# A change to a kernel

A Trainium2 kernel in Tile. Each change is traced through the code before it is run; then its result is given, and at the end why.

## The inputs

From the reference program:

~~~python
D_MODEL = 2048
BATCH = 1
SEQ = 512
DEPTH = 1
DEC_BATCH = 8
DEC_SEQ = 4
PAST_LEN = 512
PAGE_SIZE = 128
MIX = D_MODEL
GLA_HEADS = 4
GLA_WIDTH = MIX // 2
GLA_DV = GLA_WIDTH // GLA_HEADS
GLA_DK = GLA_DV // 2
GLA_RANK = 16
GLA_TAU = 16.0
GLA_CHUNK = 16
NSA_HEADS = 8
NSA_KV = 2
NSA_REP = NSA_HEADS // NSA_KV
NSA_HD = (MIX - GLA_WIDTH) // NSA_HEADS
CMP_LEN = 32
CMP_STRIDE = 16
SLC_LEN = 64
N_SELECT = 16
WINDOW = 512
WIN_BLOCK = 128
SLC_QBLOCK_TOKENS = 128
D_FF = ((8 * D_MODEL // 3 + 127) // 128) * 128
CONV_W = 3
PLE_DIM = 256
EPS = 1e-6
NEG = -1e30
FORCED = 1e6
IN_SIZES = (GLA_HEADS * GLA_DK, GLA_HEADS * GLA_DK, GLA_WIDTH, GLA_WIDTH, GLA_RANK,
            NSA_HEADS * NSA_HD,
            NSA_KV * NSA_HD, NSA_KV * NSA_HD, NSA_KV * NSA_HD,
            NSA_KV * NSA_HD, NSA_KV * NSA_HD, NSA_KV * NSA_HD,
            3 * NSA_HEADS)
N_IN = sum(IN_SIZES)
kernel_name = "hymba_gla_nsa_convffn_ple_step"
_first_inputs = setup_inputs
~~~

## The kernel

This version passes the check below. Parts that the changes do not touch are left out, as marked.

~~~python
from contextlib import ExitStack
import numpy as np
import concourse.bass as bass
import concourse.tile as tile
from concourse import mybir
F32 = mybir.dt.float32
F32R = mybir.dt.float32r
I32 = mybir.dt.int32
U8 = mybir.dt.uint8
AF = mybir.ActivationFunctionType
ALU = mybir.AluOpType
AX = mybir.AxisListType
D = 2048
KD = 16
SEQ = 512
DB = 8
DS = 4
FF = 5504
NFF = 43
EPS = 1e-6
# ... lines 21 to 26 stand in the diff
_o = 0
for _n, _w in (("ag", 16), ("fg", 16), ("yg", 16), ("bg", 16), ("ba", 4), ("gn", 2), ("cb", 43), ("cw", 129)):
    VEC[_n] = _o
    _o += _w
NVEC = _o
# ... lines 32 to 37 left out
CN = {}
# ... lines 39 to 41 left out
    CN[_n] = _o
    _o += _w
NCN = _o
def shape_constants():
# ... lines 46 to 56 left out
    cn = np.zeros((128, NCN), np.float32)
# ... lines 58 to 60 left out
    for qt in range(4):
# ... lines 62 to 64 left out
    g, bi, i = p // 64, (p // 32) % 2, p % 32
# ... lines 66 to 78 left out
def trunk(ctx, tc, I, O, stop=None, tap=None):
    nc = tc.nc
    tap = tap or (lambda name, ap: None)
    PSUM = bass.MemoryType.PSUM
    def pool(name, side, bufs=1):
        st = ctx.enter_context(ExitStack())
        p = st.enter_context(tc.tile_pool(name=name, bufs=bufs, side=side, reuse_waits="tile"))
        return p, st
    const = ctx.enter_context(tc.tile_pool(name="const", bufs=1, side="left"))
# ... lines 88 to 90 left out
    def main_ps():
        return mp.tile([128, G, 512], F32, tag="mp", bufs=2, name="mp")
    def side_ps():
        return sp.tile([128, 512], F32, tag="sp", bufs=4, name="sp")
    cn = const.tile([128, NCN], F32, name="cn")
    vec = const.tile([128, NVEC], F32, name="vec")
    ones = const.tile([128, 128], F32, name="ones")
    idx = const.tile([128, 32], I32, name="idx")
    ident = cn[:, CN["ident"]:CN["ident"] + 128]
    def v1(name, i):
        o = VEC[name] + i
        return vec[:, o:o + 1]
    def weights(parts):
        res = []
        for src, kn in parts:
            raw = wp.tile([128, 8, 128], F32, tag="raw", bufs=4, name="raw")
            nc.sync.dma_start(raw[:, :kn, :], src)
            for s in range(0, kn, 4):
                m = min(4, kn - s)
                wh = wp.tile([128, 4, 128], F32R, tag="wh", bufs=5, name="wh")
                wl = wp.tile([128, 4, 128], F32R, tag="wl", bufs=5, name="wl")
                nc.scalar.copy(wh[:, :m], raw[:, s:s + m])
                nc.vector.tensor_sub(wl[:, :m], raw[:, s:s + m], wh[:, :m].bitcast(F32))
                res += [(wh[:, i], wl[:, i]) for i in range(m)]
        return res
    def product(pp, ws, xs):
        n = len(ws)
        for k, ((wh, wl), (xh, xl)) in enumerate(zip(ws, xs)):
            for w, x, first, last in ((wh, xh, k == 0, False), (wh, xl, False, False), (wl, xh, False, k == n - 1)):
                for g in range(G):
                    nc.tensor.matmul(pp[:, g, :GN], w, x[:, g], start=first, stop=last)
    def wsrc(name, n, k0=0, k1=16):
        a = I[name]
        return [(a[n, k // 8], 8) for k in range(k0, k1, 8)]
    def rms_rows(pl, acc, n, out, tag, bufs):
# ... lines 126 to 132 left out
        nc.scalar.activation(out, out, AF.Exp, scale=-0.5)
        nc.scalar.activation(t, out, AF.Square)
        fl = lambda a: a.rearrange("p g n -> p (g n)")
        nc.vector.scalar_tensor_tensor(fl(t), fl(t), -0.5, fl(v), op0=ALU.mult, op1=ALU.mult)
        nc.vector.scalar_tensor_tensor(fl(out), fl(t), 1.5, fl(out), op0=ALU.add, op1=ALU.mult)
    xp, xp_s = pool("xn", "left")
    op_, op_s = pool("ogla", "right")
    xs_, xs_s = pool("xs", "right")
    xn = []
# ... lines 142 to 162 stand in the diff
            nc.scalar.activation(acc, xf[k], AF.Square)
            continue
        s = xs_.tile([128, G, GN], F32, tag="sq", bufs=2, name="sq")
        nc.scalar.activation(s, xf[k], AF.Square)
        nc.vector.tensor_add(acc, acc, s)
    rms_rows(xs_, acc, D, R1, "rr", 2)
# ... lines 169 to 171 left out
    gp, gp_s = pool("gla", "right")
    cgt = gp.tile([128, NCG], F32, name="cgt")
    nc.gpsimd.dma_start(cgt, I["cg"])
    wa2 = gp.tile([16, 512], F32, name="wa2")
    nc.gpsimd.dma_start(wa2, I["wa2"])
    gaT = gp.tile([16, G, GN], F32, name="gaT")
    gsig = gp.tile([56, G, GN], F32, tag="t", bufs=8, name="gsig")
    gtok = const.tile([128, 4, 24], F32, name="gtok")
# ... lines 180 to 186 stand in the diff
    s = side_ps()
    for b in range(4):
        nc.tensor.transpose(s[:, b * 32:b * 32 + 24], gsig[32:56, b // 2, (b % 2) * 128:(b % 2) * 128 + 128],
                            ident[32:56, 32:56])
    nc.vector.tensor_copy(gtok, s[:, :128].rearrange("p (b c) -> p b c", b=4)[:, :, :24])
# ... lines 192 to 197 left out
    for pr in range(4):
# ... lines 199 to 201 left out
    for pr in range(4):
        nc.vector.tensor_mul(gm[:, pr], s[:, pr * 32:pr * 32 + 24].rearrange("p (a c) -> p a c", a=3),
                             cn[:, CN["mr"]:CN["mr"] + 8].unsqueeze(1).broadcast_to([128, 3, 8]))
    nc.vector.tensor_reduce(Gs, gm, axis=AX.X, op=ALU.add)
# ... lines 206 to 221 left out
    def T(name, dt=F32):
        return gp.tile([128, G, GN], dt, tag="t", bufs=8, name=name)
# ... lines 224 to 227 left out
    def bc(a, n):
        s_ = list(a.shape)
        return a.broadcast_to(s_[:-1] + [n])
    def blk(t, b):
        return t[:, b // 2, (b % 2) * 128:(b % 2) * 128 + 128]
# ... lines 233 to 265 stand in the diff
            product(pp, weights(wsrc("w_in", ntile)), xn)
            ntile += 1
            z = gp.tile([128, G, GN], F32, tag=f"qk{i}", name="qk")
            if i == 0:
                nc.vector.scalar_tensor_tensor(z, pp[:, :, :GN], 128.0 ** -0.5, R1, op0=ALU.mult, op1=ALU.mult)
# ... lines 271 to 282 left out
        nc.scalar.activation(e, e, AF.Ln, bias=1.0)
# ... lines 284 to 291 left out
        for lo, sc in ((0, -c16), (64, c16)):
# ... lines 293 to 298 left out
        for lo, sc in ((0, -c16), (32, c16)):
# ... lines 300 to 312 left out
        sv = s.rearrange("p (b n) -> p b n", b=4)
# ... lines 314 to 328 left out
        nc.scalar.activation(qB, B, AF.Exp, scale=c16)
# ... lines 330 to 337 left out
        nc.scalar.activation(kl, kl, AF.Exp, scale=c16)
        nc.vector.tensor_mul(kl, kl, k)
        s = side_ps()
        for b in range(4):
            nc.tensor.transpose(s[:, b * 128:b * 128 + 128], blk(kl, b), ident)
        ktok = gp.tile([128, 512], F32, tag="ktok", name="ktok")
        nc.scalar.copy(ktok, s)
# ... lines 345 to 350 stand in the diff
            nc.tensor.matmul(s[:, :256], ktok[:, b * 128:b * 128 + 128], vtok[:, b], start=True, stop=True)
            n_ = gp.tile([128, 256], F32, tag="S", bufs=3, name="S")
            if b == 0:
                nc.vector.tensor_copy(n_, s[:, :256])
# ... lines 355 to 361 stand in the diff
        s = side_ps()
        nc.tensor.transpose(s[:32, :128], smp[:, 0], ident)
        kts = gp.tile([32, 128], F32, tag="kts", name="kts")
        nc.scalar.copy(kts, s[:32, :128])
        oT = []
        for dv in range(2):
# ... lines 368 to 378 left out
        for dv in range(2):
            nc.tensor.matmul(sos[dv][:, :32], vs_t[:, dv * 128:dv * 128 + 128], ATs, start=True, stop=False)
        for b2 in range(4):
# ... lines 382 to 391 left out
            for i in range(2):
                b = 2 * b2 + i
                s = side_ps()
                nc.tensor.matmul(s[:, :256], kdm[:, i], vs_t, start=True, stop=True)
                nc.vector.scalar_tensor_tensor(S0[:, i], S0[:, i], eLs[:, b:b + 1], s[:, :256],
                                               op0=ALU.mult, op1=ALU.add)
# ... lines 398 to 403 stand in the diff
        nc.vector.tensor_add(a0, a0, a1)
        rs = T("rs")
        rms_rows(gp, a0, 256, rs, "t", 8)
        for dv in range(2):
# ... lines 408 to 415 stand in the diff
            tap(f"ogla{h}{dv}", oT[dv])
    gp_s.close()
    if stop == "gla":
        return
    ap, ap_s = pool("nsa", "right")
    kp, kp_s = pool("kvt", "right")
    kT = {}
    rp = {}
    vt = {}
    vn = {}
    for ty, name in enumerate(("cmp_k", "cmp_v", "slc_k", "slc_v", "win_k", "win_v")):
# ... lines 427 to 429 left out
        elif not keep:
            vt[name] = ap.tile([128, 4, 256], F32, name="vt_" + name)
            vn[name] = ap.tile([32, 256], F32, name="vn_" + name)
        for g in range(2):
            pp = main_ps()
            product(pp, weights(wsrc("w_in", ntile)), xn)
# ... lines 436 to 446 left out
            elif not keep:
# ... lines 448 to 455 left out
                nc.scalar.copy(vn[name][:, g * 128:g * 128 + 128], s[:32, :128])
    nq = []
    qs = ap.tile([128, 2, 8, 32], F32, name="qs")
    nc.gpsimd.memset(qs, 0.0)
    for h in range(8):
# ... lines 461 to 467 stand in the diff
        for gr in range(2):
            nc.gpsimd.tensor_copy(qs[:, h // 4, 4 * gr:4 * gr + 4, 4 * r:4 * r + 4],
                                  q[:, gr, PN:].rearrange("p (b t) -> p b t", t=DS))
    xp_s.close()
    if stop == "proj":
        return
    rp_, rp_s = pool("resid", "left")
# ... lines 475 to 485 stand in the diff
    pt = cp.tile([128, 32], I32, name="pt")
    nc.gpsimd.dma_start(pt, I["page_table"].partition_broadcast(128))
    pi = cp.tile([128, 1], I32, name="pi")
    nc.gpsimd.iota(pi, pattern=[[0, 1]], base=0, channel_multiplier=1)
    nc.vector.tensor_scalar(idx, pt, 128, None, op0=ALU.mult)
    nc.vector.tensor_tensor(idx, idx, pi.broadcast_to([128, 32]), op=ALU.add)
    def gather(out, cache, b, pg):
        nc.gpsimd.indirect_dma_start(out=out, out_offset=None, in_=I[cache],
                                     in_offset=bass.IndirectOffsetOnAxis(ap=idx[:, 4 * b + pg:4 * b + pg + 1], axis=0))
    ckp = ap.tile([128, 2, 32], F32, name="ckp")
    cvp = ap.tile([128, 2, 128], F32, name="cvp")
    cks = ap.tile([128, 8, 2, 32], F32, name="cks")
    cvs = ap.tile([128, 2, 2, 128], F32, name="cvs")
    for ci, name in enumerate(("cmp_k", "cmp_v")):
# ... lines 500 to 506 stand in the diff
        nc.gpsimd.memset(hT, 0.0)
        nc.gpsimd.memset(hTp, 0.0)
        def hidden(rows, nb, out):
            s = side_ps()
            sv = s[:, :nb * 64].rearrange("p (c g n) -> p c g n", c=nb, g=2)
            for j in range(32):
                nc.tensor.matmul(sv[:, :, :, :31], w1[j // 8][:, j % 8],
                                 rows[:, :, j // 16:j // 16 + 31, :, j % 16].rearrange("p c n g -> p c g n"),
# ... lines 515 to 527 stand in the diff
            nc.scalar.copy(ckp, s[:, :64].rearrange("p (g n) -> p g n", g=2))
            s = side_ps()
            nc.tensor.matmul(s, w2[:, 0], hT.rearrange("p b g n -> p (b g n)"), start=True, stop=True)
            nc.scalar.copy(cks.rearrange("p b g n -> p (b g n)"), s)
        else:
# ... lines 533 to 541 left out
            nc.vector.tensor_copy(hs.rearrange("p i g q n -> p g i q n")[:, 1], hT[:, :, 1].rearrange("p (q i) n -> p i q n", i=2))
            s = side_ps()
            for bi in range(2):
                for g in range(2):
                    c = (2 * bi + g) * 128
# ... lines 547 to 554 stand in the diff
    tap("cvp", cvp)
    tap("cks", cks)
    tap("cvs", cvs)
    if stop == "cmp":
# ... lines 559 to 565 stand in the diff
    sv = s[:, :128].rearrange("p (q n) -> p q n", q=4)
    for pr in range(4):
        for g in range(2):
            for bi in range(2):
                c = 32 * (2 * g + bi)
                nc.tensor.matmul(sv[c:c + 32, pr, :], qs[:, g, 2 * pr + bi], cks[:, 2 * pr + bi, g],
                                 start=True, stop=True, tile_position=(0, c))
    pc = sa.tile([128, 4, 32], F32, name="pc")
    m4 = small(sa, 4, "m4")
    nc.vector.tensor_reduce(m4, sv[:, :, :31], axis=AX.X, op=ALU.max)
    nc.gpsimd.memset(pc, 0.0)
    nc.vector.tensor_sub(pc[:, :, :31], sv[:, :, :31], m4.unsqueeze(2).broadcast_to([128, 4, 31]))
    nc.scalar.activation(pc[:, :, :31], pc[:, :, :31], AF.Exp)
    s4 = small(sa, 4, "s4")
    nc.vector.tensor_reduce(s4, pc[:, :, :31], axis=AX.X, op=ALU.add)
    nc.vector.reciprocal(s4, s4)
    nc.vector.tensor_mul(s4, s4, Gs[:, :, 0])
    nc.vector.tensor_mul(pc, pc, s4.unsqueeze(2).broadcast_to([128, 4, 32]))
    s = side_ps()
    nc.tensor.transpose(s[:, :128], pc.rearrange("p q n -> p (q n)"), ident)
    pcT = sa.tile([128, 128], F32, name="pcT")
    nc.scalar.copy(pcT, s[:, :128])
    for pr in range(4):
        s = side_ps()
        for g in range(2):
            for bi in range(2):
                c = 32 * (2 * g + bi)
                nc.tensor.matmul(s[c:c + 32, :128], pcT[32 * pr:32 * pr + 31, c:c + 32],
# ... lines 594 to 690 stand in the diff
        nc.vector.tensor_reduce(m8, pc, axis=AX.X, op=ALU.max)
        nc.vector.tensor_sub(pc, pc, m8.unsqueeze(2).broadcast_to([128, 8, 32]))
        nc.scalar.activation(pc, pc, AF.Exp)
        nc.vector.tensor_mul(pc, pc, mk("cmpmul"))
        nc.vector.tensor_reduce(s8, pc, axis=AX.X, op=ALU.add)
        nc.vector.tensor_scalar(s8, s8, 1e-30, None, op0=ALU.max)
        nc.vector.reciprocal(s8, s8)
        nc.vector.tensor_mul(s8, s8, gtok[:, qt, 0:8])
        nc.vector.tensor_mul(pc, pc, s8.unsqueeze(2).broadcast_to([128, 8, 32]))
# ... lines 700 to 747 stand in the diff
        return
    ap_s.close()
    op_s.close()
    x2, x2_s = pool("x2", "right")
    ac, ac_s = pool("acc", "right")
# ... lines 753 to 762 stand in the diff
        nc.scalar.activation(h, t, AF.Copy, scale=v1("fg", n))
        nc.vector.scalar_tensor_tensor(flat(l), flat(t), v1("fg", n), flat(h.bitcast(F32)),
                                       op0=ALU.mult, op1=ALU.subtract)
        xn.append((h, l))
# ... lines 767 to 779 left out
    cvo = fp.tile([128, NFF, 18], F32, name="cvo")
# ... lines 781 to 783 left out
    for pi_, nph in enumerate(PHASES):
        hid = []
        for c in range(c0, c0 + nph):
# ... lines 787 to 812 left out
            hi = fp.tile([128, G, GN], F32R, tag=f"hh{i}", name="hh")
            lo = fp.tile([128, G, GN], F32R, tag=f"hl{i}", name="hl")
            split(hi, lo, u)
            hid.append((hi, lo))
        for n in range(KD):
            pp = main_ps()
# ... lines 819 to 846 stand in the diff
        product(pp, weights([(I["w_proj"][n], 2)]), pT)
        pj = yp.tile([128, G, GN], F32, tag="pj", bufs=2, name="pj")
        nc.scalar.copy(pj, pp[:, :, :GN])
        pp = main_ps()
        product(pp, weights(wsrc("w_gate", n)), xn)
        sg = yp.tile([128, G, GN], F32, tag="sgt", bufs=2, name="sgt")
# ... lines 853 to 874 left out
def tiles(w, k0, k1, kn):
    n = w.shape[1] // 128
    u = (k1 - k0) // kn
    return np.ascontiguousarray(w[k0 * 128:k1 * 128].reshape(u, kn, 128, n, 128).transpose(3, 0, 2, 1, 4))
def w_in_order(w):
    seg = lambda a, n: w[:, a:a + n]
    first = np.zeros((w.shape[0], 128), w.dtype)
    first[:, 0:16] = seg(3072, 16)
# ... lines 883 to 889 stand in the diff
    a = {}
    g = lambda n: np.asarray(x[n])
    a["xT"] = fm((g("x_prompt"), g("x_sample"))).reshape(16, 128, G, GN)
    a["w_in"] = tiles(w_in_order(g("w_in")[0]), 0, 16, 8)
    vec = np.zeros((128, NVEC), np.float32)
# ... lines 895 to 909 left out
    a["w_out"] = tiles(g("w_out")[0], 0, 16, 8)
    a["cmp_w2"] = np.stack([g("cmp_wk2")[0], g("cmp_wv2")[0]], axis=1)
    a["cmp_w1"] = np.stack([g("cmp_wk1")[0], g("cmp_wv1")[0]]).reshape(2, 4, 8, 128, 128).transpose(0, 1, 3, 2, 4)
    a["page_table"] = g("page_table").reshape(32)
# ... lines 914 to 924 stand in the diff
    for i, n in enumerate(PHASES):
        a["w_dn%d" % i] = tiles(g("ffn_w_down")[0], c0, c0 + n, n)[:, 0]
        c0 += n
    a["w_gate"] = tiles(g("ple_w_gate")[0], 0, 16, 8)
# ... lines 929 to 932 left out
OUTS = {
    "gla_p": (4, 128, 256),
    "gla_s": (8, 4, 128, 256),
    "cmp_k": (2, 128, G, GN),
    "cmp_v": (2, 128, G, GN),
    "slc_k": (2, 128, G, GN),
# ... lines 939 to 946 stand in the diff
def unfm(a):
    c = a.shape[0]
    return a[:, :, :PN].reshape(c, SEQ).T, a[:, :, PN:].reshape(c, DB * DS).T
def unpack(r):
    yp, ys = unfm(r["yT"].reshape(D, G, GN))
    p, s = [], []
    for n in ("cmp_k", "cmp_v", "slc_k", "slc_v", "win_k", "win_v"):
# ... lines 954 to 961 stand in the diff
    out = [yp.reshape(1, SEQ, D), ys.reshape(DB, DS, D)] + p
    out += [r["gla_p"].reshape(1, 1, 4, 128, 256), conv[0:2].reshape(1, 1, 2, FF)] + s
    out += [r["gla_s"].reshape(1, DB, 4, 128, 256), conv[2:].reshape(1, DB, 2, FF)]
    return tuple(np.ascontiguousarray(o) for o in out)
def kernel(**inputs):
    import concourse.bacc as bacc
    from concourse.bass_utils import run_bass_kernel_spmd
    nc = bacc.Bacc("TRN2", target_bir_lowering=False, num_devices=1)
    arrays = pack(inputs)
# ... lines 971 to 977 stand in the diff
    return unpack({n: np.asarray(r.results[0]["out_" + n]) for n in OUTS})
~~~

## The check

Each version is built for the chip and then run in the instruction-level simulator with its race detector on. The run must end, and the outputs must be finite and agree with the reference within bounds. A version can fail by a data race, a semaphore race, a deadlock, NaN or inf, wrong values, a read of memory that it has not written, or a refusal by the build. The simulator fills memory that was never written with NaN and refuses most reads of bytes that still belong to an earlier tile. Tile gives a tile its slot at its first write; tiles of one tag take their slots in the order in which the code first writes them, while other ready work may be reordered; a deadlock over slots is found when the kernel is built.

## Change 1, to the kernel above

~~~diff
--- before.py
+++ after.py
@@ -21,6 +21,7 @@
 NEG = -1e30
 G, GN, PN = 2, 272, 256
 GT = G * GN
+FILL = [2]
 PHASES = [7, 6, 6, 6, 6, 6, 6]
 ATT_SCALE = 128.0 ** -0.5
 VEC = {}
@@ -142,21 +143,32 @@
     xf = []
     acc = xs_.tile([128, G, GN], F32, name="acc")
     sq = [None, None]
-    nc.scalar.dma_start(vec, I["vec"])
-    for k in range(KD):
-        t = xs_.tile([128, G, GN], F32, tag="xf", bufs=16, name="xf")
-        nc.scalar.dma_start(t, I["xT"][k])
-        xf.append(t)
+    nc.sync.dma_start(vec, I["vec"])
+    def load_x(k0, k1):
+        for k in range(k0, k1):
+            t = xs_.tile([128, G, GN], F32, tag="xf", bufs=16, name="xf")
+            nc.sync.dma_start(t, I["xT"][k])
+            xf.append(t)
+    def split_x(k0, k1):
+        for k in range(k0, k1):
+            h = xp.tile([128, G, GN], F32R, name=f"xh{k}")
+            l = xp.tile([128, G, GN], F32R, name=f"xl{k}")
+            nc.scalar.activation(h, xf[k], AF.Copy, scale=v1("ag", k))
+            nc.vector.scalar_tensor_tensor(l.rearrange("p g n -> p (g n)"), xf[k].rearrange("p g n -> p (g n)"),
+                                           v1("ag", k), h.bitcast(F32).rearrange("p g n -> p (g n)"),
+                                           op0=ALU.mult, op1=ALU.subtract)
+            xn.append((h, l))
+    w0 = I["w_in"][0]
+    load_x(0, 1)
+    w_first = weights([(w0[0], 8)])
+    split_x(0, 1)
+    load_x(1, 6)
+    split_x(1, 6)
+    w_first += weights([(w0[1], 8)])
+    load_x(6, KD)
+    split_x(6, KD)
     nc.gpsimd.memset(ones, 1.0)
     nc.gpsimd.dma_start(cn, I["cn"])
-    for k in range(KD):
-        h = xp.tile([128, G, GN], F32R, name=f"xh{k}")
-        l = xp.tile([128, G, GN], F32R, name=f"xl{k}")
-        nc.scalar.activation(h, xf[k], AF.Copy, scale=v1("ag", k))
-        nc.vector.scalar_tensor_tensor(l.rearrange("p g n -> p (g n)"), xf[k].rearrange("p g n -> p (g n)"),
-                                       v1("ag", k), h.bitcast(F32).rearrange("p g n -> p (g n)"),
-                                       op0=ALU.mult, op1=ALU.subtract)
-        xn.append((h, l))
     R1 = xp.tile([128, G, GN], F32, name="R1")
     for k in range(KD):
         if k == 0:
@@ -180,7 +192,7 @@
     gtoks = const.tile([32, 24], F32, name="gtoks")
     Gs = const.tile([128, 4, 3], F32, name="Gs")
     pp = main_ps()
-    product(pp, weights(wsrc("w_in", 0)), xn)
+    product(pp, w_first, xn)
     nc.vector.tensor_mul(gaT, pp[0:16, :, :GN], R1[0:16])
     nc.vector.tensor_mul(gsig[32:56], pp[32:56, :, :GN], R1[32:56])
     nc.scalar.activation(gsig[32:56], gsig[32:56], AF.Sigmoid)
@@ -233,33 +245,6 @@
     o_gla = []
     ntile = 1
     for h in range(4):
-        vtok = gp.tile([128, 4, 256], F32, tag="vtok", name="vtok")
-        vs_t = gp.tile([32, 256], F32, tag="vs_t", name="vs_t")
-        for dv in range(2):
-            pp = main_ps()
-            product(pp, weights(wsrc("w_in", ntile)), xn)
-            ntile += 1
-            vT = gp.tile([128, G, GN], F32, tag="vT", bufs=2, name="vT")
-            nc.vector.tensor_mul(vT, pp[:, :, :GN], R1)
-            s = side_ps()
-            for b in range(4):
-                nc.tensor.transpose(s[:, b * 128:b * 128 + 128], blk(vT, b), ident)
-            nc.scalar.copy(vtok[:, :, dv * 128:dv * 128 + 128], s.rearrange("p (b c) -> p b c", b=4))
-            vst = gp.tile([128, 32], F32, tag="vst", bufs=2, name="vst")
-            nc.gpsimd.tensor_copy(vst.rearrange("p (g n) -> p g n", g=2), vT[:, :, PN:])
-            s = side_ps()
-            nc.tensor.transpose(s[:32, :128], vst, ident)
-            nc.scalar.copy(vs_t[:, dv * 128:dv * 128 + 128], s[:32, :128])
-        sg = []
-        for dv in range(2):
-            pp = main_ps()
-            product(pp, weights(wsrc("w_in", ntile)), xn)
-            ntile += 1
-            gr = T("gr")
-            nc.vector.tensor_mul(gr, pp[:, :, :GN], R1)
-            z = gp.tile([128, G, GN], F32, tag="sg", bufs=2, name="sg")
-            nc.scalar.activation(z, gr, AF.Silu)
-            sg.append(z)
         qk = []
         for i in range(2):
             pp = main_ps()
@@ -345,6 +330,23 @@
         smp = gp.tile([128, 3, 32], F32, tag="smp", name="smp")
         for i, src in enumerate((kl, kd, qB)):
             nc.gpsimd.tensor_copy(smp[:, i].rearrange("p (g n) -> p g n", g=2), src[:, :, PN:])
+        vtok = gp.tile([128, 4, 256], F32, tag="vtok", name="vtok")
+        vs_t = gp.tile([32, 256], F32, tag="vs_t", name="vs_t")
+        for dv in range(2):
+            pp = main_ps()
+            product(pp, weights(wsrc("w_in", ntile)), xn)
+            ntile += 1
+            vT = gp.tile([128, G, GN], F32, tag="vT", bufs=2, name="vT")
+            nc.vector.tensor_mul(vT, pp[:, :, :GN], R1)
+            s = side_ps()
+            for b in range(4):
+                nc.tensor.transpose(s[:, b * 128:b * 128 + 128], blk(vT, b), ident)
+            nc.scalar.copy(vtok[:, :, dv * 128:dv * 128 + 128], s.rearrange("p (b c) -> p b c", b=4))
+            vst = gp.tile([128, 32], F32, tag="vst", bufs=2, name="vst")
+            nc.gpsimd.tensor_copy(vst.rearrange("p (g n) -> p g n", g=2), vT[:, :, PN:])
+            s = side_ps()
+            nc.tensor.transpose(s[:32, :128], vst, ident)
+            nc.scalar.copy(vs_t[:, dv * 128:dv * 128 + 128], s[:32, :128])
         S = [None]
         for b in range(4):
             s = side_ps()
@@ -355,7 +357,7 @@
             else:
                 nc.vector.scalar_tensor_tensor(n_, S[b], eL[:, b:b + 1], s[:, :256], op0=ALU.mult, op1=ALU.add)
             S.append(n_)
-        nc.scalar.dma_start(O["gla_p"][h], S[4])
+        nc.sync.dma_start(O["gla_p"][h], S[4])
         s = side_ps()
         nc.tensor.matmul(s[:32, :32], smp[:, 1], smp[:, 2], start=True, stop=True)
         nc.vector.copy_predicated(ATs, sm_, s[:32, :32])
@@ -398,6 +400,16 @@
             nc.gpsimd.dma_start(O["gla_s"][2 * b2:2 * b2 + 2, h].rearrange("b k v -> k b v"), S0)
         for dv in range(2):
             nc.scalar.copy(oT[dv][:, :, PN:], sos[dv][:, :32].rearrange("p (g n) -> p g n", g=2))
+        sg = []
+        for dv in range(2):
+            pp = main_ps()
+            product(pp, weights(wsrc("w_in", ntile)), xn)
+            ntile += 1
+            gr = T("gr")
+            nc.vector.tensor_mul(gr, pp[:, :, :GN], R1)
+            z = gp.tile([128, G, GN], F32, tag="sg", bufs=2, name="sg")
+            nc.scalar.activation(z, gr, AF.Silu)
+            sg.append(z)
         a0, a1 = T("a0"), T("a1")
         nc.scalar.activation(a0, oT[0], AF.Square)
         nc.scalar.activation(a1, oT[1], AF.Square)
@@ -408,8 +420,9 @@
             f = flat(oT[dv])
             nc.vector.scalar_tensor_tensor(f, f, v1("gn", dv), flat(rs), op0=ALU.mult, op1=ALU.mult)
             nc.vector.tensor_mul(oT[dv], oT[dv], sg[dv])
-            hi = op_.tile([128, G, GN], F32R, name=f"ogh{h}{dv}")
-            lo = op_.tile([128, G, GN], F32R, name=f"ogl{h}{dv}")
+            if dv == 0:
+                og = op_.tile([128, 2, 2, G, GN], F32R, tag=f"og{h}", name=f"og{h}")
+            hi, lo = og[:, dv, 0], og[:, dv, 1]
             nc.scalar.copy(hi, oT[dv])
             nc.vector.tensor_sub(lo, oT[dv], hi.bitcast(F32))
             o_gla.append((hi, lo))
@@ -461,7 +474,7 @@
         pp = main_ps()
         product(pp, weights(wsrc("w_in", ntile)), xn)
         ntile += 1
-        q = ap.tile([128, G, GN], F32, name=f"nq{h}")
+        q = ap.tile([128, G, GN], F32, tag=f"nq{h}", name=f"nq{h}")
         nc.vector.scalar_tensor_tensor(q, pp[:, :, :GN], ATT_SCALE, R1, op0=ALU.mult, op1=ALU.mult)
         nq.append(q)
         r = h % 4
@@ -475,11 +488,15 @@
     resid = []
     def first_half(n):
         t = rp_.tile([128, G, GN], F32, name=f"resid{n}")
-        nc.scalar.dma_start(t, I["xT"][n])
+        nc.gpsimd.dma_start(t, I["xT"][n])
         pp = main_ps()
         product(pp, weights(wsrc("w_out", n, 0, 8)), o_gla)
         nc.vector.tensor_add(t, t, pp[:, :, :GN])
         resid.append(t)
+    def fill(n):
+        for _ in range(n):
+            if len(resid) < KD:
+                first_half(len(resid))
     cp, cp_s = pool("cmp", "left")
     w2 = cp.tile([128, 2, 128], F32, name="w2")
     nc.gpsimd.dma_start(w2, I["cmp_w2"])
@@ -500,7 +517,7 @@
         w1 = []
         for u in range(4):
             t = cp.tile([128, 8, 128], F32, tag="w1", bufs=4, name="w1")
-            nc.sync.dma_start(t, I["cmp_w1"][ci, u])
+            nc.gpsimd.dma_start(t, I["cmp_w1"][ci, u])
             w1.append(t)
         hT = cp.tile([128, 8, 2, 32], F32, tag="hT", name="hT")
         hTp = cp.tile([128, 2, 32], F32, tag="hTp", name="hTp")
@@ -515,13 +532,15 @@
                                  start=j == 0, stop=j == 31)
             nc.scalar.activation(out[:, :, :, :31], sv[:, :, :, :31], AF.Gelu_apprx_tanh)
         hidden(rp[name].unsqueeze(1), 1, hTp.unsqueeze(1))
-        for half in range(2):
-            rows = cp.tile([128, 4, 32, 2, 16], F32, tag="rows", name="rows")
-            for b in range(4):
+        fill(1)
+        for pr in range(4):
+            rows = cp.tile([128, 2, 32, 2, 16], F32, tag="rows", bufs=2, name="rows")
+            for bi in range(2):
                 for pg in range(4):
-                    gather(rows[:, b, 8 * pg:8 * pg + 8].rearrange("p n g j -> p (n g j)"), "cache_" + name,
-                           4 * half + b, pg)
-            hidden(rows, 4, hT[:, 4 * half:4 * half + 4])
+                    gather(rows[:, bi, 8 * pg:8 * pg + 8].rearrange("p n g j -> p (n g j)"), "cache_" + name,
+                           2 * pr + bi, pg)
+            hidden(rows, 2, hT[:, 2 * pr:2 * pr + 2])
+            fill(FILL[0])
         if ci == 0:
             s = side_ps()
             nc.tensor.matmul(s[:, :64], w2[:, 0], hTp.rearrange("p g n -> p (g n)"), start=True, stop=True)
@@ -547,8 +566,6 @@
                     nc.tensor.matmul(s[:, c:c + 128], hs[:, bi, g].rearrange("p q n -> p (q n)"), w2[:, 1],
                                      start=True, stop=True)
             nc.scalar.copy(cvs.rearrange("p i g d -> p (i g d)"), s)
-        for n in range(4):
-            first_half(4 * ci + n)
     cp_s.close()
     kp_s.close()
     tap("ckp", ckp)
@@ -559,7 +576,16 @@
         return
     def small(pl, n, name, bufs=4):
         return pl.tile([128, n], F32, tag=name, bufs=bufs, name=name)
-    sa, sa_s = pool("sattn", "left")
+    bp, bp_s = pool("onsa", "left")
+    tp, tp_s = pool("pattn", "left")
+    sa = tp
+    onh, onl = [], []
+    for h in range(8):
+        onh.append(bp.tile([128, G, GN], F32R, name=f"onh{h}"))
+        if h < 4:
+            onl.append(bp.tile([128, G, GN], F32R, name=f"onl{h}"))
+        else:
+            onl.append(ap.tile([128, G, GN], F32R, tag=f"nq{h - 4}", name=f"onl{h}"))
     OS = ap.tile([128, 8, 32], F32, name="OS")
     oacc = [sa.tile([128, 128], F32, name=f"oacc{p}") for p in range(4)]
     s = side_ps()
@@ -594,97 +620,112 @@
                                  cvs[32 * pr:32 * pr + 31, bi, g], start=True, stop=True,
                                  tile_position=(32 * pr, c))
         nc.scalar.copy(oacc[pr], s[:, :128])
-    for pr in range(4):
-        for bri, br in ((2, "win"), (1, "slc")):
-            Kt = sa.tile([128, 2, 4, 2, 128], F32, tag="KV", bufs=3, name="Kt")
-            Vt = sa.tile([128, 2, 4, 256], F32, tag="KV", bufs=3, name="Vt")
-            for bi in range(2):
-                b = 2 * pr + bi
-                if br == "win":
-                    nc.scalar.dma_start(Kt[:, bi].rearrange("p c g t -> p (c g t)"), I["state_win_k"][b])
-                    nc.scalar.dma_start(Vt[:, bi], I["state_win_v"][b])
-                    nc.scalar.dma_start(O["win_k_old"][b], Kt[:, bi].rearrange("p c g t -> p (c g t)"))
-                    nc.scalar.dma_start(O["win_v_old"][b], Vt[:, bi])
+    sst = {}
+    nkv = [0]
+    def s_load(pr, bri):
+        Kt, Vt = [], []
+        for bi in range(2):
+            b = 2 * pr + bi
+            KV = op_.tile([128, 4, 512], F32, tag=f"og{nkv[0] % 4}", name="KV")
+            nkv[0] += 1
+            if bri == 2:
+                nc.sync.dma_start(KV, I["state_win"][b])
+                nc.sync.dma_start(O["win_old"][b], KV)
+            else:
+                for pg in range(4):
+                    gather(KV[:, pg], "cache_slc", b, pg)
+            Kt.append(KV[:, :, :256].rearrange("p c (g t) -> p c g t", g=2))
+            Vt.append(KV[:, :, 256:])
+        sst["kv", pr, bri] = Kt, Vt
+    quad = [(g, bi, 32 * (2 * g + bi)) for g in range(2) for bi in range(2)]
+    def s_a(pr, bri):
+        Kt, Vt = sst["kv", pr, bri]
+        br = ("slc", "win")[bri - 1]
+        sp_ = side_ps()
+        sn = side_ps()
+        for g, bi, c in quad:
+            nc.tensor.matmul(sp_[c:c + 32, :], qs[:, g, 2 * pr + bi], Kt[bi][:, :, g],
+                             start=True, stop=True, tile_position=(0, c))
+        for g, bi, c in quad:
+            nc.tensor.matmul(sn[c:c + 32, :32], qs[:, g, 2 * pr + bi], kT[br + "_k", g][:, :, PN:],
+                             start=True, stop=True, tile_position=(0, c))
+        P = sa.tile([128, 544], F32, tag="P", bufs=3, name="P")
+        if br == "win":
+            nc.vector.tensor_add(sp_[:, 0:4], sp_[:, 0:4], cn[:, CN["winneg"]:CN["winneg"] + 4])
+        o = CN["newneg"] + 32 * pr
+        nc.vector.tensor_add(sn[:, :32], sn[:, :32], cn[:, o:o + 32])
+        ma, mb = small(sa, 1, "ma"), small(sa, 1, "mb")
+        nc.vector.tensor_reduce(ma, sp_, axis=AX.X, op=ALU.max, negate=True)
+        nc.vector.tensor_reduce(mb, sn[:, :32], axis=AX.X, op=ALU.max, negate=True)
+        nc.vector.tensor_tensor(ma, ma, mb, op=ALU.min)
+        sa1, sb1 = small(sa, 1, "sa1"), small(sa, 1, "sb1")
+        nc.scalar.activation(P[:, :512], sp_, AF.Exp, bias=ma, accum_out=sa1)
+        nc.scalar.activation(P[:, 512:], sn[:, :32], AF.Exp, bias=ma, accum_out=sb1)
+        nc.vector.tensor_add(sa1, sa1, sb1)
+        nc.vector.reciprocal(sa1, sa1)
+        nc.vector.tensor_scalar(P, P, sa1, Gs[:, pr, bri:bri + 1], op0=ALU.mult, op1=ALU.mult)
+        sst["P", pr, bri] = P
+    def s_b(pr, bri):
+        P = sst.pop(("P", pr, bri))
+        s = side_ps()
+        for c in range(4):
+            nc.tensor.transpose(s[:, c * 128:c * 128 + 128], P[:, c * 128:c * 128 + 128], ident)
+        PT = sa.tile([128, 4, 128], F32, tag="PT", bufs=3, name="PT")
+        nc.vector.tensor_copy(PT, s.rearrange("p (c q) -> p c q", c=4))
+        s = side_ps()
+        nc.tensor.transpose(s[:32, :128], P[:, 512:], ident)
+        PN_ = sa.tile([32, 128], F32, tag="PN", bufs=2, name="PN")
+        nc.scalar.copy(PN_, s[:32, :128])
+        sst["T", pr, bri] = PT, PN_
+    def s_c(pr, bri):
+        PT, PN_ = sst.pop(("T", pr, bri))
+        Kt, Vt = sst.pop(("kv", pr, bri))
+        br = ("slc", "win")[bri - 1]
+        s = side_ps()
+        for kc in range(5):
+            for g, bi, c in quad:
+                gs = slice(128 * g, 128 * g + 128)
+                if kc < 4:
+                    nc.tensor.matmul(s[c:c + 32, :128], PT[:, kc, c:c + 32], Vt[bi][:, kc, gs],
+                                     start=kc == 0, stop=False, tile_position=(0, c))
                 else:
-                    for pg in range(4):
-                        gather(Kt[:, bi, pg].rearrange("p g t -> p (g t)"), "cache_slc_k", b, pg)
-                        gather(Vt[:, bi, pg], "cache_slc_v", b, pg)
-            sp_ = side_ps()
-            sn = side_ps()
+                    nc.tensor.matmul(s[c:c + 32, :128], PN_[:, c:c + 32], vn[br + "_v"][:, gs],
+                                     start=False, stop=True, tile_position=(0, c))
+        nc.vector.tensor_add(oacc[pr], oacc[pr], s[:, :128])
+        if bri == 1:
+            s = side_ps()
+            nc.tensor.transpose(s[:, :128], oacc[pr], ident)
             for g in range(2):
-                for bi in range(2):
-                    c = 32 * (2 * g + bi)
-                    nc.tensor.matmul(sp_[c:c + 32, :], qs[:, g, 2 * pr + bi], Kt[:, bi, :, g],
-                                     start=True, stop=True, tile_position=(0, c))
-            for g in range(2):
-                for bi in range(2):
-                    c = 32 * (2 * g + bi)
-                    nc.tensor.matmul(sn[c:c + 32, :32], qs[:, g, 2 * pr + bi], kT[br + "_k", g][:, :, PN:],
-                                     start=True, stop=True, tile_position=(0, c))
-            P = sa.tile([128, 544], F32, tag="P", bufs=2, name="P")
-            if br == "win":
-                nc.vector.tensor_add(sp_[:, 0:4], sp_[:, 0:4], cn[:, CN["winneg"]:CN["winneg"] + 4])
-            o = CN["newneg"] + 32 * pr
-            nc.vector.tensor_add(sn[:, :32], sn[:, :32], cn[:, o:o + 32])
-            ma, mb = small(sa, 1, "ma"), small(sa, 1, "mb")
-            nc.vector.tensor_reduce(ma, sp_, axis=AX.X, op=ALU.max, negate=True)
-            nc.vector.tensor_reduce(mb, sn[:, :32], axis=AX.X, op=ALU.max, negate=True)
-            nc.vector.tensor_tensor(ma, ma, mb, op=ALU.min)
-            sa1, sb1 = small(sa, 1, "sa1"), small(sa, 1, "sb1")
-            nc.scalar.activation(P[:, :512], sp_, AF.Exp, bias=ma, accum_out=sa1)
-            nc.scalar.activation(P[:, 512:], sn[:, :32], AF.Exp, bias=ma, accum_out=sb1)
-            nc.vector.tensor_add(sa1, sa1, sb1)
-            nc.vector.reciprocal(sa1, sa1)
-            nc.vector.tensor_scalar(P, P, sa1, Gs[:, pr, bri:bri + 1], op0=ALU.mult, op1=ALU.mult)
-            s = side_ps()
-            for c in range(4):
-                nc.tensor.transpose(s[:, c * 128:c * 128 + 128], P[:, c * 128:c * 128 + 128], ident)
-            PT = sa.tile([128, 4, 128], F32, tag="PT", bufs=2, name="PT")
-            nc.vector.tensor_copy(PT, s.rearrange("p (c q) -> p c q", c=4))
-            s = side_ps()
-            nc.tensor.transpose(s[:32, :128], P[:, 512:], ident)
-            PN_ = sa.tile([32, 128], F32, tag="PN", bufs=2, name="PN")
-            nc.scalar.copy(PN_, s[:32, :128])
-            s = side_ps()
-            for kc in range(5):
-                for g in range(2):
-                    for bi in range(2):
-                        c = 32 * (2 * g + bi)
-                        gs = slice(128 * g, 128 * g + 128)
-                        if kc < 4:
-                            nc.tensor.matmul(s[c:c + 32, :128], PT[:, kc, c:c + 32], Vt[:, bi, kc, gs],
-                                             start=kc == 0, stop=False, tile_position=(0, c))
-                        else:
-                            nc.tensor.matmul(s[c:c + 32, :128], PN_[:, c:c + 32], vn[br + "_v"][:, gs],
-                                             start=False, stop=True, tile_position=(0, c))
-            nc.vector.tensor_add(oacc[pr], oacc[pr], s[:, :128])
-        s = side_ps()
-        nc.tensor.transpose(s[:, :128], oacc[pr], ident)
-        for g in range(2):
-            nc.vector.tensor_copy(
-                OS[:, 4 * g:4 * g + 4, 8 * pr:8 * pr + 8].rearrange("p r (b t) -> p b r t", t=DS),
-                s[:, 64 * g:64 * g + 64].rearrange("p (b r t) -> p b r t", b=2, t=DS)[:, :, :4])
-        first_half(8 + pr)
-    sa_s.close()
-    tap("OS", OS)
-    if stop == "sattn":
-        return
-    bp, bp_s = pool("onsa", "left")
-    tp, tp_s = pool("pattn", "left")
-    onh = [bp.tile([128, G, GN], F32R, name=f"onh{h}") for h in range(8)]
-    onl = [bp.tile([128, G, GN], F32R, name=f"onl{h}") for h in range(8)]
+                nc.vector.tensor_copy(
+                    OS[:, 4 * g:4 * g + 4, 8 * pr:8 * pr + 8].rearrange("p r (b t) -> p b r t", t=DS),
+                    s[:, 64 * g:64 * g + 64].rearrange("p (b r t) -> p b r t", b=2, t=DS)[:, :, :4])
+    sunits = [(pr, bri) for pr in range(4) for bri in (2, 1)]
+    def sample_step(i):
+        if i == 0:
+            s_load(*sunits[0])
+        if i + 1 < len(sunits):
+            s_load(*sunits[i + 1])
+        if i < len(sunits):
+            s_a(*sunits[i])
+        if 0 <= i - 1 < len(sunits):
+            s_b(*sunits[i - 1])
+        if 0 <= i - 2 < len(sunits):
+            s_c(*sunits[i - 2])
+        if i == len(sunits) + 1:
+            tap("OS", OS)
+            for h in range(8):
+                split(onh[h][:, :, PN:], onl[h][:, :, PN:], OS[:, h].rearrange("p (g n) -> p g n", g=2))
     def split(hi, lo, src):
         nc.scalar.copy(hi, src)
         nc.vector.tensor_sub(lo, src, hi.bitcast(F32))
-    for h in range(8):
-        split(onh[h][:, :, PN:], onl[h][:, :, PN:], OS[:, h].rearrange("p (g n) -> p g n", g=2))
-    for qt in range(4):
-        nk = 128 * (qt + 1)
+    pcTs = {}
+    st = {}
+    def cmp_prompt(qt):
         s = side_ps()
         sv = s[:, :256].rearrange("p (h n) -> p h n", h=8)
         for h in range(8):
             nc.tensor.matmul(sv[:, h], blk(nq[h], qt), ckp[:, h // 4], start=True, stop=True)
-        pc = tp.tile([128, 8, 32], F32, tag="pc", bufs=2, name="pc")
+        pc = tp.tile([128, 8, 32], F32, tag="pc", bufs=1, name="pc")
         m8, s8 = small(tp, 8, "m8", 2), small(tp, 8, "s8", 2)
         mk = lambda n: cn[:, CN[n] + 32 * qt:CN[n] + 32 * qt + 32].unsqueeze(1).broadcast_to([128, 8, 32])
         nc.vector.tensor_add(pc, sv, mk("cmpneg"))
@@ -700,48 +741,73 @@
         s = side_ps()
         for g in range(2):
             nc.tensor.transpose(s[:, g * 128:g * 128 + 128], pc[:, 4 * g:4 * g + 4].rearrange("p h n -> p (h n)"), ident)
-        pcT = tp.tile([128, 2, 128], F32, tag="pcT", bufs=2, name="pcT")
+        pcT = tp.tile([128, 2, 128], F32, tag="pcT", bufs=4, name="pcT")
         nc.scalar.copy(pcT, s[:, :256].rearrange("p (g q) -> p g q", g=2))
-        for h in range(8):
-            g, r = h // 4, h % 4
-            qv = blk(nq[h], qt)
-            pts = []
-            for bri, br in ((1, "slc"), (2, "win")):
-                K = kT[br + "_k", g]
-                s = side_ps()
-                n0 = min(nk, 256)
-                nc.tensor.matmul(s[:, :n0], qv, K[:, 0, :n0], start=True, stop=True)
-                if nk > 256:
-                    nc.tensor.matmul(s[:, 256:nk], qv, K[:, 1, :nk - 256], start=True, stop=True)
-                nc.vector.tensor_add(s[:, nk - 128:nk], s[:, nk - 128:nk], cn[:, CN["causal"]:CN["causal"] + 128])
-                ma, sa1 = small(tp, 1, "ma"), small(tp, 1, "sa1")
-                nc.vector.tensor_reduce(ma, s[:, :nk], axis=AX.X, op=ALU.max, negate=True)
-                P = tp.tile([128, 512], F32, tag="P", bufs=2, name="P")
-                nc.scalar.activation(P[:, :nk], s[:, :nk], AF.Exp, bias=ma, accum_out=sa1)
-                nc.vector.reciprocal(sa1, sa1)
-                nc.vector.tensor_scalar(P[:, :nk], P[:, :nk], sa1, gtok[:, qt, bri * 8 + h:bri * 8 + h + 1],
-                                        op0=ALU.mult, op1=ALU.mult)
-                s = side_ps()
-                for c in range(qt + 1):
-                    cs = slice(c * 128, c * 128 + 128)
-                    nc.tensor.transpose(s[:, cs], P[:, cs], ident)
-                PT = tp.tile([128, 512], F32, tag="PT", bufs=2, name="PT")
-                if bri == 1:
-                    nc.scalar.copy(PT[:, :nk], s[:, :nk])
-                else:
-                    nc.vector.tensor_copy(PT[:, :nk], s[:, :nk])
-                pts.append((PT, vt[br + "_v"]))
-            s = side_ps()
-            so = s[:, :128]
-            nc.tensor.matmul(so, cvp[32 * r:32 * r + 31, g], pcT[32 * r:32 * r + 31, g], start=True, stop=False)
-            for i, (PT, V) in enumerate(pts):
-                for c in range(qt + 1):
-                    nc.tensor.matmul(so, V[:, c, g * 128:g * 128 + 128], PT[:, c * 128:c * 128 + 128],
-                                     start=False, stop=i == 1 and c == qt)
-            split(blk(onh[h], qt), blk(onl[h], qt), so)
-        first_half(12 + qt)
+        pcTs[qt] = pcT
+    def att_a(qt, h, bri):
+        br = ("slc", "win")[bri]
+        nk = 128 * (qt + 1)
+        K, qv = kT[br + "_k", h // 4], blk(nq[h], qt)
+        s = side_ps()
+        n0 = min(nk, 256)
+        nc.tensor.matmul(s[:, :n0], qv, K[:, 0, :n0], start=True, stop=True)
+        if nk > 256:
+            nc.tensor.matmul(s[:, 256:nk], qv, K[:, 1, :nk - 256], start=True, stop=True)
+        nc.vector.tensor_add(s[:, nk - 128:nk], s[:, nk - 128:nk], cn[:, CN["causal"]:CN["causal"] + 128])
+        ma, sa1 = small(tp, 1, "ma"), small(tp, 1, "sa1")
+        nc.vector.tensor_reduce(ma, s[:, :nk], axis=AX.X, op=ALU.max, negate=True)
+        P = tp.tile([128, 544], F32, tag="P", bufs=3, name="P")
+        nc.scalar.activation(P[:, :nk], s[:, :nk], AF.Exp, bias=ma, accum_out=sa1)
+        nc.vector.reciprocal(sa1, sa1)
+        gc = (bri + 1) * 8 + h
+        nc.vector.tensor_scalar(P[:, :nk], P[:, :nk], sa1, gtok[:, qt, gc:gc + 1], op0=ALU.mult, op1=ALU.mult)
+        st["P", qt, h, bri] = P
+    def att_b(qt, h, bri):
+        nk = 128 * (qt + 1)
+        P = st.pop(("P", qt, h, bri))
+        s = side_ps()
+        for c in range(qt + 1):
+            cs = slice(c * 128, c * 128 + 128)
+            nc.tensor.transpose(s[:, cs], P[:, cs], ident)
+        PT = tp.tile([128, 512], F32, tag="PT", bufs=3, name="PT")
+        if bri == 0:
+            nc.scalar.copy(PT[:, :nk], s[:, :nk])
+        else:
+            nc.vector.tensor_copy(PT[:, :nk], s[:, :nk])
+        st["T", qt, h, bri] = PT
+    def att_c(qt, h, bri):
+        if bri == 0:
+            return
+        g, r = h // 4, h % 4
+        s = side_ps()
+        so = s[:, :128]
+        pcT = pcTs[qt]
+        nc.tensor.matmul(so, cvp[32 * r:32 * r + 31, g], pcT[32 * r:32 * r + 31, g], start=True, stop=False)
+        for i, br in enumerate(("slc", "win")):
+            PT, V = st.pop(("T", qt, h, i)), vt[br + "_v"]
+            for c in range(qt + 1):
+                nc.tensor.matmul(so, V[:, c, g * 128:g * 128 + 128], PT[:, c * 128:c * 128 + 128],
+                                 start=False, stop=i == 1 and c == qt)
+        split(blk(onh[h], qt), blk(onl[h], qt), so)
+    def half_out(n, g):
+        pp = main_ps()
+        product(pp, weights([(I["w_out"][n, 1][:, 4 * g:4 * g + 4], 4)]), list(zip(onh, onl))[4 * g:4 * g + 4])
+        nc.vector.tensor_add(resid[n], resid[n], pp[:, :, :GN])
+    for qt in range(4):
+        cmp_prompt(qt)
+    units = [(qt, 4 * g + r, bri) for g in range(2) for qt in range(4) for r in range(4) for bri in range(2)]
+    for i in range(len(units) + 3):
+        if i < len(units):
+            att_a(*units[i])
+        if 0 <= i - 2 < len(units):
+            att_b(*units[i - 2])
+        if 0 <= i - 3 < len(units):
+            att_c(*units[i - 3])
+        if i % 3 == 0 and i // 3 < 10:
+            sample_step(i // 3)
+        if i >= 35 and i % 2 == 1:
+            half_out((i - 35) // 2, 0)
     tp_s.close()
-    o_nsa = list(zip(onh, onl))
     for h in range(8):
         tap(f"onsa{h}", onh[h].bitcast(F32))
     if stop == "attn":
@@ -753,10 +819,8 @@
     acc = ac.tile([128, G, GN], F32, name="acc2")
     xn = []
     for n in range(KD):
-        pp = main_ps()
-        product(pp, weights(wsrc("w_out", n, 8, 16)), o_nsa)
+        half_out(n, 1)
         t = resid[n]
-        nc.vector.tensor_add(t, t, pp[:, :, :GN])
         tap(f"h1_{n}", t)
         h = x2.tile([128, G, GN], F32R, name=f"x2h{n}")
         l = x2.tile([128, G, GN], F32R, name=f"x2l{n}")
@@ -819,28 +883,29 @@
             product(pp, weights([(I["w_dn%d" % pi_][n], nph)]), hid)
             nc.vector.tensor_add(resid[n], resid[n], pp[:, :, :GN])
         c0 += nph
-    nc.scalar.dma_start(O["conv"], cvo)
+    nc.sync.dma_start(O["conv"], cvo)
     for n in range(KD):
         tap(f"h2_{n}", resid[n])
     fp_s.close()
     x2_s.close()
     if stop == "ffn":
         return
-    yp, yp_s = pool("ple", "right")
+    ya, ya_s = pool("h2", "right")
+    yf, yf_s = pool("pf", "right")
     pT = []
     for k in range(2):
-        t = yp.tile([128, G, GN], F32, tag="pf", bufs=2, name="pf")
-        nc.scalar.dma_start(t, I["pT"][k])
-        h = yp.tile([128, G, GN], F32R, name=f"ph{k}")
-        l = yp.tile([128, G, GN], F32R, name=f"pl{k}")
+        t = yf.tile([128, G, GN], F32, tag="pf", bufs=2, name="pf")
+        nc.sync.dma_start(t, I["pT"][k])
+        h = ya.tile([128, G, GN], F32R, name=f"ph{k}")
+        l = ya.tile([128, G, GN], F32R, name=f"pl{k}")
         split(h, l, t)
         pT.append((h, l))
-    xn = []
+    h2 = [[ya.tile([128, G, GN], F32R, name=f"h2{c}{n}") for c in "hl"] for n in range(14)]
+    yp, yp_s = pool("ple", "right")
+    h2 += [[yp.tile([128, G, GN], F32R, name=f"h2{c}{n}") for c in "hl"] for n in range(14, KD)]
     for n in range(KD):
-        h = yp.tile([128, G, GN], F32R, name=f"h2h{n}")
-        l = yp.tile([128, G, GN], F32R, name=f"h2l{n}")
-        split(h, l, resid[n])
-        xn.append((h, l))
+        split(h2[n][0], h2[n][1], resid[n])
+    xn = h2
     acc = yp.tile([128, G, GN], F32, name="acc3")
     for n in range(KD):
         pp = main_ps()
@@ -883,7 +948,7 @@
     first[:, 32:56] = seg(5648, 24)
     cols = [first]
     for h in range(4):
-        cols += [seg(1024 + 256 * h, 256), seg(2048 + 256 * h, 256), seg(128 * h, 128), seg(512 + 128 * h, 128)]
+        cols += [seg(128 * h, 128), seg(512 + 128 * h, 128), seg(1024 + 256 * h, 256), seg(2048 + 256 * h, 256)]
     cols += [seg(4112, 1536), seg(3088, 1024)]
     return np.concatenate(cols, axis=1)
 def pack(x):
@@ -914,11 +979,11 @@
     for n in ("cache_cmp_k", "cache_cmp_v"):
         c = g(n)[0]
         a[n] = c.reshape(-1, 8, 16, 2, 128).transpose(0, 4, 1, 3, 2).reshape(-1, 256)
-    c = g("cache_slc_k")[0]
-    a["cache_slc_k"] = c.transpose(0, 3, 2, 1).reshape(-1, 256)
-    a["cache_slc_v"] = g("cache_slc_v")[0].reshape(-1, 256)
-    a["state_win_k"] = g("state_win_k")[0].reshape(DB, 4, 128, 2, 128).transpose(0, 4, 1, 3, 2).reshape(DB, 128, 1024)
-    a["state_win_v"] = g("state_win_v")[0].reshape(DB, 4, 128, 256).transpose(0, 2, 1, 3)
+    ck, cv = g("cache_slc_k")[0], g("cache_slc_v")[0]
+    a["cache_slc"] = np.concatenate([ck.transpose(0, 3, 2, 1).reshape(-1, 256), cv.reshape(-1, 256)], axis=1)
+    sk = g("state_win_k")[0].reshape(DB, 4, 128, 2, 128).transpose(0, 4, 1, 3, 2).reshape(DB, 128, 4, 256)
+    sv = g("state_win_v")[0].reshape(DB, 4, 128, 256).transpose(0, 2, 1, 3)
+    a["state_win"] = np.concatenate([sk, sv], axis=3)
     up = g("ffn_w_up")[0].reshape(D, 2, NFF, 128).transpose(0, 2, 1, 3).reshape(D, 2 * FF)
     a["w_up"] = tiles(up, 0, 16, 8)
     c0 = 0
@@ -939,8 +1004,7 @@
     "slc_v": (2, 128, G, GN),
     "win_k": (2, 128, G, GN),
     "win_v": (2, 128, G, GN),
-    "win_k_old": (8, 128, 1024),
-    "win_v_old": (8, 128, 4, 256),
+    "win_old": (8, 128, 4, 512),
     "conv": (128, NFF, 18),
     "yT": (16, 128, G, GN),
 }
@@ -954,8 +1018,9 @@
         a, b = unfm(r[n].reshape(256, G, GN))
         p.append(a.reshape(1, 1, SEQ, 2, 128))
         s.append(b.reshape(1, DB, DS, 2, 128))
-    old_k = r["win_k_old"].reshape(DB, 128, 4, 2, 128).transpose(0, 2, 4, 3, 1).reshape(1, DB, SEQ, 2, 128)
-    old_v = r["win_v_old"].transpose(0, 2, 1, 3).reshape(1, DB, SEQ, 2, 128)
+    old = r["win_old"]
+    old_k = old[..., :256].reshape(DB, 128, 4, 2, 128).transpose(0, 2, 4, 3, 1).reshape(1, DB, SEQ, 2, 128)
+    old_v = old[..., 256:].transpose(0, 2, 1, 3).reshape(1, DB, SEQ, 2, 128)
     s[4] = np.concatenate([old_k[:, :, DS:], s[4]], axis=2)
     s[5] = np.concatenate([old_v[:, :, DS:], s[5]], axis=2)
     conv = r["conv"].transpose(2, 1, 0).reshape(18, FF)
@@ -971,7 +1036,7 @@
     I = {n: nc.dram_tensor("in_" + n, a.shape, mybir.dt.from_np(a.dtype), kind="ExternalInput").ap()
          for n, a in arrays.items()}
     O = {n: nc.dram_tensor("out_" + n, shape, F32, kind="ExternalOutput").ap() for n, shape in OUTS.items()}
-    with tile.TileContext(nc) as tc:
+    with tile.TileContext(nc, schedule_with_timeline_sim=True) as tc:
         with ExitStack() as ctx:
             trunk(ctx, tc, I, O)
     r = run_bass_kernel_spmd(nc, [{"in_" + n: a for n, a in arrays.items()}], core_ids=[0])
~~~

### Trace

1. Hunks in order.
- `FILL = [2]`.
- Start: `vec`, `xT` and the first weight block move to the sync queue; `load_x`/`split_x` interleave them; `w_first` is held early (tags raw, wh, wl, xf).
- GLA: the order becomes q,k, then v, then gate; `w_in_order` is changed to match. `gla_p` stores on sync.
- `og{h}`: one tile [128,2,2,G,GN] replaces the hi/lo pairs in `op_`.
- `nq{h}` gets an explicit tag.
- resid and w1 loads go to gpsimd; `fill`; `rows` becomes [128,2,32,2,16] with bufs=2.
- `bp`/`tp` open earlier; `onl[4..7]` use tags nq0..nq3.
- Sample attention becomes `s_load`/`s_a`/`s_b`/`s_c`, with KV in tags og0..og3.
- Prompt attention becomes `att_a`/`att_b`/`att_c`; `half_out` splits the second half by g.
- The conv store and the pT loads on sync; PLE pools divided.
- Packing: `cache_slc`, `state_win`, `win_old`.
- `schedule_with_timeline_sim=True`.

2. Does `w_first` exhaust its slots? Each call has kn=8, so s=0 and 4 give two wh and two wl; two calls give four of each against bufs=5. `product(pp, w_first, xn)` holds the first matmuls to read them and no other `weights` call stands between in the printed lines. List length is 16, as is `xn`. `v1("ag", k)` reads `vec`, whose DMA is written before. The slots suffice.

3. Column order: per head `cols` is q (128), k (128), v (256), gate (256). The loop reads tile 1 = q, 2 = k, 3-4 = v, 5-6 = gate, and `ntile` advances six per head. Code and packing agree. `vtok` and `vs_t` are written before the state matmul and `ATs` product; `sg` is written before `tensor_mul(oT[dv], oT[dv], sg[dv])`. T("gr") is short-lived, between oT completion and a0.

4. `og` tile: 2*2*544*4 = 8704 bytes; KV is 4*512*4 = 8192 bytes, so it fits the same slot. The four og tiles are read by `first_half`. Are all sixteen calls made before KV takes the slots? Per ci: `fill(1)` then four times `fill(2)` = 9; two ci give 18, capped by `len(resid) < KD` at 16. The last call is in the ci=1 loop, before `sample_step(0)`. So the GLA tiles can be released without any help from the sample code.

5. `rows`: 2*32*2*16 = 2048 floats, and `rows[:, bi, 8*pg:8*pg+8]` covers 256 floats, one gathered row. `hidden(rows, 2, hT[:, 2*pr:2*pr+2])` fills batches 0..7 over pr 0..3. `sv` has nb*64 = 128 columns. The shapes hold.

6. `onl[4..7]` on tags nq0..nq3. First written by `split(... onl[h][:, :, PN:] ...)` in `sample_step(9)`, at i=27. Unit index for g=0 is qt*8+r*2+bri, so units 28..31 (qt=3, h=2,3) still read nq[2], nq[3] in later code. The write to onl[6] must be held until `att_a` of unit 29, and onl[7] until unit 31. Do those units need onl[6]? `att_a` writes side, ma, sa1 and P tiles, none of which depends on the sample split; `half_out(0, 0)` comes at i=35 and reads h 0..3 only. Later ready work may pass the held write, so this place alone forms no cycle.

7. KV slots. `pool(name, side, bufs=1)` and `op_.tile([128, 4, 512], F32, tag=f"og{nkv[0] % 4}", name="KV")` give one slot per tag, four in all, two units' worth.
- sample_step(0): `s_load` unit 0 takes nkv 0,1 = og0, og1; unit 1 takes 2,3 = og2, og3. Then `s_a(0)`.
- sample_step(1): `s_load` unit 2 takes nkv 4,5 = og0, og1. Then `s_a(1)`, `s_b(0)`.
- sample_step(2): `s_load` unit 3 takes og2, og3. Then `s_a(2)`, `s_b(1)`, `s_c(0)`.
Who last reads unit 0's KV? `s_c(0)`, through `Vt[bi][:, kc, gs]`, kc 0..3. So unit 2's first write (the `state_win` DMA) cannot get og0 until `s_c(0)` is finished.

8. Can `s_c(0)` run ahead of `s_a(2)`, as the held write in step 6 was passed? `s_a(2)` begins `sp_ = side_ps()`, and the first write of that tile is `matmul(sp_[c:c + 32, :], qs[...], Kt[bi][:, :, g])` with Kt of unit 2, in og0. `s_c(0)` begins with `s = side_ps()`, first written by its kc=0 matmul. Both carry tag "sp", and tiles of a tag are first written in code order. In code, `s_a(*sunits[i])` precedes `s_c(*sunits[i - 2])`. So the first write of `s_c(0)`'s side tile must follow the first write of `s_a(2)`'s `sp_`.
The chain: sp_(unit 2) first write <- DMA into KV(unit 2) in og0 <- release of KV(unit 0) <- `s_c(0)` matmul on Vt <- slot for its `s`, after sp_(unit 2). It closes on itself. Four PSUM slots do not help, since the order of first writes, not their number, blocks.

9. Is there an escape? A middle trip, step 4: unit 5 loads og2,og3, last held by unit 3 read in `s_c(3)` at step 5, yet `s_a(5)` also stands before `s_c(3)` in step 5. Same shape each time. The prompt units' side tiles after i=6 queue behind as well. A fifth and sixth KV tile or another order would avoid it, and neither is printed. The timeline flag alters how the schedule is estimated; nothing printed shows it lifting the order of one tag.

10. Remaining places. `att_b` trails `att_a` by two with P bufs=3: shared tag P with the sample also drawing from it. In the printed order at i=6, `att_a(6)`, `att_b(4)`, then `s_a(2)` takes P while prompt P of units 5, 6 and the sample's P of unit 1 are live: unit 1's P is read in `s_b(1)`, after `s_a(2)`. Live: 5, 6, sample 1 = three, and sample 2 is a fourth on three slots. Its write needs a release from `att_b(5)` (i=7) or `s_b(1)`, which use side tiles placed after sp_/sn of unit 2; those two are written before P(2), so `s_b(1)` could proceed if its side slot frees. sp_ and sn are held until P(2) is written, leaving two of four for `s_b(1)`; it closes without a cycle.
`half_out` shapes: `w_out[n,1][:, 0:4]` with kn 4 gives four pairs against four. `win_old` packing and unpacking both split at 256. The space totals cannot be formed from the printed lines.

11. Weighing: the KV cycle of steps 7-8 is independent of timing and is found while the schedule is built, before any simulation. Space in the rearranged pools is a lesser, unformable risk. The forecast is a slot deadlock at build, at `sample_step(2)`.

Verdict before the run: it deadlocks (chance of passing: 8 in 100).

### Result

The version was refused by the build.

~~~text
AssertionError: In a pool, same tags must have the same bufs, align_bytes and offset, but bufs 4 != 1 or align_bytes 32 != 32 or offset None != None for pcT
  line 1041, in kernel: trunk(ctx, tc, I, O)
  line 797, in trunk: cmp_prompt(qt)
  line 744, in cmp_prompt: pcT = tp.tile([128, 2, 128], F32, tag="pcT", bufs=4, name="pcT")
~~~

## Trying a fix

The build refuses the `pcT` allocation in `cmp_prompt`: its tag was registered with one buffer and is now requested with 4; alignment and offset agree. The sample compression code runs first and calls `sa.tile([128, 128], F32, name="pcT")`, with neither tag nor bufs, so it takes tag `pcT` and the default count 1. The added line `sa = tp` puts it in the same pool as the prompt tile, which the change raised to `bufs=4` because `pcTs` keeps four. With both calls in one pool, a repair must give them one count or separate tags. Asking for four in the first call keeps the four prompt tiles and adds no bytes beyond their slots. Among the printed tiles now sharing `tp`, `pc` agrees at 1, `ma` and `sa1` at 4, and `P` and `PT` at 3.

~~~diff
--- before.py
+++ after.py
@@ -610,5 +610,5 @@
     s = side_ps()
     nc.tensor.transpose(s[:, :128], pc.rearrange("p q n -> p (q n)"), ident)
-    pcT = sa.tile([128, 128], F32, name="pcT")
+    pcT = sa.tile([128, 128], F32, tag="pcT", bufs=4, name="pcT")
     nc.scalar.copy(pcT, s[:, :128])
     for pr in range(4):
~~~

Both `pcT` calls now declare four buffers. The fourth prompt tile waits only for the sample tile, whose matmuls precede it in code, so the shared tag forms no cycle. The build can then reach the schedule, where the `KV` cycle of steps 7 and 8 probably shows: unit 2 needs og0 before `s_a(2)`, while `s_c(0)` holds it and comes later on tag sp. Pool space is also unverified. A pass is therefore unlikely. Chance of passing: 12 in 100.

The patched version deadlocked.

~~~text
DeadlockException: Deadlock detected!
Tile KV_8660 (needed by I-8661, InstDMACopy from kernel.py::632) is waiting for a slot of tag 'og0' of pool 'ogla' (bufs=1); all of that tag's slots are held by KV_8565.
Tile KV_8663 (needed by I-8664, InstDMACopy from kernel.py::632) is waiting for a slot of tag 'og1' of pool 'ogla' (bufs=1); all of that tag's slots are held by KV_8568.
Tile wh_10218 (needed by I-10220, InstTensorCopy from kernel.py::113) is waiting for a slot of tag 'wh' (without tag= or offset=, a tile's tag is its name) of pool 'w' (bufs=5); all of that tag's slots are held by wh_10014, wh_10080, wh_10148, wh_9882, wh_9948.
Tile raw_10508 (needed by I-10509, InstDMACopy from kernel.py::108) is waiting for a slot of tag 'raw' (without tag= or offset=, a tile's tag is its name) of pool 'w' (bufs=4); all of that tag's slots are held by raw_10216, raw_10286, raw_10358, raw_10432.
[cut]
~~~

### A second try, on top of the first

The first fault is gone: tracing passes `pcT`, and the deadlock it hid now shows. `KV_8660` and `KV_8663`, written by the DMAs at line 632, wait for og0 and og1, held by `KV_8565` and `KV_8568`, which fit units 2 and 0. Unit 0 is released only after `s_c(0)` reads `Vt`. In `sample_step(2)` that call follows `s_a(2)`, and both use tag sp. The first write of `s_a(2)` needs unit 2's K, so the side tile of `s_c(0)` cannot come before it. The `wh_10218` and `raw_10508` waits are likely consequences, in `half_out` work behind the stalled attention; the message is cut. The step must issue `s_c(i - 2)` before `s_a(i)`. This needs no more SBUF, unlike two more KV slots, and holds for every unit.

~~~diff
--- before.py
+++ after.py
@@ -706,10 +706,10 @@
         if i + 1 < len(sunits):
             s_load(*sunits[i + 1])
+        if 0 <= i - 2 < len(sunits):
+            s_c(*sunits[i - 2])
         if i < len(sunits):
             s_a(*sunits[i])
         if 0 <= i - 1 < len(sunits):
             s_b(*sunits[i - 1])
-        if 0 <= i - 2 < len(sunits):
-            s_c(*sunits[i - 2])
         if i == len(sunits) + 1:
             tap("OS", OS)
~~~

`s_c(0)` uses results of steps 0 and 1 only, so it can release og0 and og1 before `s_a(2)` takes its side tile; later units repeat this. Tag P still needs `s_b(1)` to free a third slot, with `sp_` and `sn` holding two of four side slots, and PT gets its release from the preceding `s_c`. `OS` is still complete before the split at step 9. Remaining risks are the cut part of the message, pool space and the held `onl` writes. Chance of passing: 77 in 100.

The patched version passed the check.

The run confirms that `s_c(i - 2)` ahead of `s_a(i)` lets the schedule be built and the values agree; the patched version was not run on a chip. Both patches cure their faults for the check. They give up a little freedom: `s_a(i)` takes its side slots after `s_c(i - 2)`, and the fourth prompt `pcT` waits for the sample tile. A tag of its own would spare that wait. "The step must issue" is too strong, since the same text names two more KV slots.

## Why change 1 failed

Within a pool, tiles of one tag must have the same bufs, align_bytes and offset, by the message's own rule; here only the bufs differed. Before the change the two pcT tiles lived in separate pools, "sattn" (closed by `sa_s.close()`) and "pattn", so default bufs and `bufs=2` never met.

The second fault rests on the rule that tiles of one tag are first written in code order. Where a tile's first write waits, directly or through its inputs, for a slot of another tag, the work that frees that slot must not itself need a later tile of the first tile's tag. Work that needs no such tile may still run ahead of the held write. Before the change the sample code finished its value matmuls for one unit before it began the next unit's scores, so this order could not close on itself.

On a chip. The build refuses this version, so no program exists and nothing reaches a chip.

The trace in hindsight. No step quoted `sa = tp`. Step 1 recorded only that `bp`/`tp` open earlier. Step 1 was also wrong to say that the first weight block moves to the sync queue: `weights`, which the change leaves alone, already loads `raw` with `nc.sync.dma_start`. Nothing in the failure turns on that. Step 10 saw that the sample and prompt parts share the tag P, but it never listed the other names in the merged pool. The untagged `name="pcT"` was never compared with `tag="pcT", bufs=4`; both lines and the one-buffer default of `pool` were printed.

Step 11 also ranked wrongly. A slot deadlock is found by the scheduler, which works on leaving the TileContext, whereas this assertion stops `trunk` while it is still creating tiles. It comes first although the cycle exists.

Steps 7 and 8 held. With the assertion out of the way, the first try ended in a deadlock on the slots those steps name, and the patched version, with `s_c` ahead of `s_a`, passed. Step 9 had named another order as one way out.

To carry over. When a change merges two tile pools into one, list every tag in the merged pool, counting an untagged tile under its name, and compare the bufs, align_bytes and offset of each pair that coincides. Do this before tracing slot cycles, because this assertion fires while the tiles are being created. Then trace the cycles all the same, since the assertion can hide one.
